# A change to a kernel

A Trainium2 kernel in raw Bass. Each change is traced through the code before it is run; then its result is given, and at the end why.

## The inputs

From the reference program:

~~~python
D_MODEL = 1024
BATCH = 1
SEQ = 1024
DEPTH = 1
DEC_BATCH = 8
DEC_SEQ = 8
PAST_LEN = 1024
PAGE_SIZE = 128
D_MIX = D_MODEL
HEAD_DIM = 64
H_GLA = (3 * D_MIX) // (8 * HEAD_DIM)
GLA_DK = HEAD_DIM // 2
GLA_DV = HEAD_DIM
GLA_LR = 16
GLA_GATE_NORM = 16.0
GLA_CHUNK = 64
GLA_W = H_GLA * GLA_DV
POOL_WIDTH = D_MIX // 4
POOL_WINDOWS = (2, 4, 8, 16)
POOL_GROUP = POOL_WIDTH // 4
POOL_HIST = 16 - 1
H_FOX = (3 * D_MIX) // (8 * HEAD_DIM)
FOX_W = H_FOX * HEAD_DIM
Q_BLOCK = 128
N_META = 16
EPS = 1e-6
SPLIT_SIZES = (H_GLA * GLA_DK, H_GLA * GLA_DK, GLA_W, GLA_LR, GLA_W,
               POOL_WIDTH, POOL_WIDTH,
               FOX_W, FOX_W, FOX_W, H_FOX, FOX_W)
D_IN = sum(SPLIT_SIZES)
SPLIT_IDX = tuple(sum(SPLIT_SIZES[:i + 1]) for i in range(len(SPLIT_SIZES) - 1))
kernel_name = "hymba_gla_pool_fox_step"
_drawn_inputs = setup_inputs
def setup_inputs(seed: int = 0) -> dict:
    key = jax.random.key(seed)
    ks = jax.random.split(key, 24)
    n_pages = PAST_LEN // PAGE_SIZE
    n_used = DEC_BATCH * n_pages
    n_phys = (n_used * 5) // 4
    nrm = jax.random.normal
    page_table = jax.random.permutation(ks[0], n_phys)[:n_used].reshape(DEC_BATCH, n_pages).astype(jnp.int32)
    fox_bias_base = jnp.linspace(1.0, 4.0, H_FOX)[None, :]
    return {
        "x_prompt": nrm(ks[1], (BATCH, SEQ, D_MODEL), jnp.float32),
        "x_sample": nrm(ks[2], (DEC_BATCH, DEC_SEQ, D_MODEL), jnp.float32),
        "cache_fox_k": nrm(ks[3], (DEPTH, n_phys, PAGE_SIZE, H_FOX, HEAD_DIM), jnp.float32),
        "cache_fox_v": nrm(ks[4], (DEPTH, n_phys, PAGE_SIZE, H_FOX, HEAD_DIM), jnp.float32),
        "cache_fox_logf": jax.nn.log_sigmoid(2.0 + 0.5 * nrm(ks[5], (DEPTH, n_phys, PAGE_SIZE, H_FOX), jnp.float32)),
        "state_gla": 0.5 * nrm(ks[6], (DEPTH, DEC_BATCH, H_GLA, GLA_DK, GLA_DV), jnp.float32),
        "state_pool": nrm(ks[7], (DEPTH, DEC_BATCH, POOL_HIST, POOL_WIDTH), jnp.float32),
        "page_table": page_table,
        "meta_tokens": nrm(ks[8], (N_META, D_MODEL), jnp.float32),
        "norm_pre": 1.0 + 0.05 * nrm(ks[9], (DEPTH, D_MODEL), jnp.float32),
        "norm_post": 1.0 + 0.05 * nrm(ks[10], (DEPTH, D_MODEL), jnp.float32),
        "w_in": nrm(ks[11], (DEPTH, D_MODEL, D_IN), jnp.float32) * D_MODEL ** -0.5,
        "gla_w_up": nrm(ks[12], (DEPTH, GLA_LR, H_GLA * GLA_DK), jnp.float32) * GLA_LR ** -0.5,
        "gla_b_gate": 0.1 * nrm(ks[13], (DEPTH, H_GLA * GLA_DK), jnp.float32),
        "gla_norm": 1.0 + 0.05 * nrm(ks[14], (DEPTH, GLA_DV), jnp.float32),
        "pool_w": nrm(ks[15], (DEPTH, 4, POOL_GROUP, POOL_GROUP), jnp.float32) * POOL_GROUP ** -0.5,
        "pool_scale": 1.0 + 0.1 * nrm(ks[16], (DEPTH, POOL_WIDTH), jnp.float32),
        "fox_b_f": fox_bias_base + 0.3 * nrm(ks[17], (DEPTH, H_FOX), jnp.float32),
        "w_out": nrm(ks[18], (DEPTH, D_MIX, D_MODEL), jnp.float32) * D_MIX ** -0.5,
    }
def setup_inputs(seed=0):
    import zlib
    import numpy as np
    out = dict(_drawn_inputs(seed))
    spreads = {}
    factors = {'cache_fox_logf': 3.956}
    for name, (base, spread) in spreads.items():
        noise = np.random.default_rng([zlib.crc32(name.encode()), seed]).standard_normal(out[name].shape)
        drawn = base * np.exp(spread * noise) if base else spread * noise
        out[name] = __import__('jax').numpy.asarray(drawn.astype(out[name].dtype))
    for name, factor in factors.items():
        out[name] = (out[name] * factor).astype(out[name].dtype)
    return out
~~~

## The kernel

This version passes the check below. Parts that the changes do not touch are left out, as marked.

~~~python
from contextlib import ExitStack
import concourse.bass as bass
from concourse import mybir
F32 = mybir.dt.float32
F32R = mybir.dt.float32r
BF16 = mybir.dt.bfloat16
I32 = mybir.dt.int32
ALU = mybir.AluOpType
ACT = mybir.ActivationFunctionType
AX = mybir.AxisListType
P = 128
D = 1024
KT = D // P
SEQ, NMETA = 1024, 16
NB, TS = 8, 8
LP = NMETA + SEQ
NS = NB * TS
NT = LP + NS
TH = NT // 3
NTILE = SEQ // P
# ... lines 21 to 23 left out
PAGE, NPAGE = 128, 8
PAST = PAGE * NPAGE
HIST = 15
CH = 64
# ... lines 28 to 42 left out
CHUNKS += [[(W_FV + P * i, 0, P)] for i in range(3)]
CHUNKS += [[(W_FG + P * i, 0, P)] for i in range(3)]
# ... lines 45 to 71 stand in the diff
    steps = []
    for b in range(NB):
        steps += [("R", ("page_kT", b, g)) for g in range(NPAGE)] + [("S", ("seq", b))]
        if b:
            steps += [("R", (k, b - 1)) for k in ("s_probsT_a", "s_probsT_b", "s_attend", "s_outT")]
# ... lines 77 to 79 left out
    order, given = [], 0
# ... lines 81 to 85 left out
    for n, (j, p) in enumerate(units):
        order += [("S", ("fox", j, 2 * p)), ("S", ("fox", j, 2 * p + 1))]
        mine = []
        if 1 <= n < last:
            upto = round(len(steps) * sum(weight[:n]) / sum(weight))
            mine, given = steps[given:upto], upto
# ... lines 92 to 110 left out
PROJ = [k[1] for k in SUSERS if k[0] == "proj"]
# ... lines 112 to 118 left out
def build(nc, a, o):
    with ExitStack() as ctx:
        def sb(name, shape, dt=F32):
            return ctx.enter_context(nc.sbuf_tensor(name, shape, dt))
        def sem(name):
            return ctx.enter_context(nc.semaphore(name))
        YF = sb("YF", [P, 14 * NT])
        Y = YF[:, 0:8 * NT].rearrange("p (s t) -> p s t", t=NT)
        QK = YF[:, 8 * NT:14 * NT].rearrange("p (s t) -> p s t", t=NT)
        xrows = YF[:, 0:9 * D].rearrange("p (t n) -> p t n", n=D)
        VR = sb("VR", [P, 10, 384])
        ident = sb("ident", [P, P])
# ... lines 131 to 147 left out
        eps = small[:, 13:14]
        one = small[:, 14:15]
        ssq = small[:, 15:24]
# ... lines 151 to 165 left out
        PS = ctx.enter_context(nc.psum_tensor("PS", [P, 8, 512], F32))
        def stage(*tensors):
            with ExitStack() as s:
                return [s.enter_context(nc.sbuf_tensor(n, d, t)) for n, d, t in tensors]
        region_a = ("RA", [P, 6 * NT], F32)
        RA, wr, wh, wl, xh, xl = stage(
# ... lines 172 to 202 left out
        kd_rows = Y[:, 5:7, :].rearrange("p s t -> p (s t)")[:, 0:9 * 192].rearrange("p (b n) -> p b n", n=192)
        kd_meta = QK[0:NMETA, 4, H * P:H * P + 192]
        kd_seq = Y[:, 5:7, :].rearrange("p s t -> p (s t)")[0:NS, 0:NB * 192].rearrange("p (b n) -> p b n", n=192)
        aT = YF[:, 5 * NT + 9 * 192:5 * NT + 9 * 192 + 2 * H * P].rearrange("p (a h t) -> p a h t", a=2, h=H)
        q_heads = [x.rearrange("p (h t) -> p h t", h=H) for x in (QK[:, 4, 0:H * P], q_odd[:, :])]
        gstate_s = QK[:, 5, 0:2 * NB * DV].rearrange("p (g b v) -> p g b v", g=2, b=NB)
# ... lines 209 to 214 stand in the diff
        s_rows = VR[0:96, 9, 0:P]
        nf_d = nc.dram_tensor("minus_F", [NB, H, PAST + TS], F32, kind="Internal").ap()
        d_x = [sem(f"d_x{t}") for t in range(9)]
        d_const, d_poolw = sem("d_const"), sem("d_poolw")
        d_w = [sem("d_w0"), sem("d_w1")]
        d_hist, d_idx, d_lf, d_ptab = sem("d_hist"), sem("d_idx"), sem("d_lf"), sem("d_ptab")
        d_nf, d_fl, d_s0 = sem("d_nf"), sem("d_fl"), sem("d_s0")
        d_out = sem("d_out")
        d_pool_out, d_state_out, d_k_out = sem("d_pool_out"), sem("d_state_out"), sem("d_k_out")
        d_k, d_v = [sem("d_k0"), sem("d_k1")], [sem("d_v0"), sem("d_v1")]
        d_bias = [sem("d_bias0"), sem("d_bias1")]
        d_wo = [sem("d_wo0"), sem("d_wo1")]
        d_post, d_xres, d_y = sem("d_post"), sem("d_xres"), sem("d_y")
        consts_set, pool_step = sem("consts_set"), sem("pool_step")
# ... lines 229 to 234 stand in the diff
        ring_full = sem("ring_full")
        ring_free = [sem("ring_free0"), sem("ring_free1")]
        s_full = sem("s_full")
        s_free = [sem("s_free0"), sem("s_free1")]
        act_step, dve_step = sem("act_step"), sem("dve_step")
        abs_done, ln_done, b_done, e_done, kd_sub, kd_exp = (
            sem("abs_done"), sem("ln_done"), sem("b_done"), sem("e_done"), sem("kd_sub"), sem("kd_exp"))
        zf_done, negF_done, page_scanned, fnew_done = sem("zf_done"), sem("negF_done"), sem("page_scanned"), sem("fnew_done")
        kb_moved = sem("kb_moved")
# ... lines 244 to 250 stand in the diff
        fmax_done = sem("fmax_done")
        wohi_done, wolo_done = sem("wohi_done"), sem("wolo_done")
        yhi_done, ylo_done = sem("yhi_done"), sem("ylo_done")
        zstat_done, z_done, y_done = sem("zstat_done"), sem("z_done"), sem("y_done")
# ... lines 255 to 269 left out
        def thirds(ap):
            return ap.rearrange("p (a t) -> p a t", t=TH)
        def chunk_stored(eng, c):
            eng.wait_ge(in_free[c % 2], c // 2 + 1)
# ... lines 274 to 279 left out
        def s_emptied(eng, user):
            eng.wait_ge(s_free[slot_of(user)], SN[user] + 1)
        def s_ready(eng, user):
            eng.wait_ge(s_full, SF[user] + 1)
# ... lines 284 to 287 left out
        def xcols(t):
            return [(0, P, NMETA + P * t)] if t < NTILE else [(0, NS, LP), (NS, NS + NMETA, 0)]
        def n_of(t):
# ... lines 291 to 298 stand in the diff
            src = ring_ready(eng, key)
            lo, hi = 3 * i, min(3 * i + 3, j + 2)
            full = min(hi, j + 1) - lo
            if full:
                ins = copy(probT[:, u % 2, lo:lo + full, :], src[:, 0:P * full].rearrange("p (b q) -> p b q", q=P))
# ... lines 304 to 309 stand in the diff
        wdst = wr[:, :, :, :]
        w_src = a["w_in"][0].rearrange("(k p) n -> p k n", p=P)
        W_COUNT = []
        for c in range(NCHUNK):
            W_COUNT.append((W_COUNT[c - 2] if c >= 2 else 0) + 16 * len(CHUNKS[c]))
        @block.sync
        def _(sp):
            def load_x(t):
                if t < NTILE:
                    sp.dma_start(xrows[:, t, :], a["x_prompt"][0, P * t:P * t + P, :]).then_inc(d_x[t], 16)
                else:
                    sp.dma_start(xrows[0:NS, t, :], a["x_sample"].rearrange("b t n -> (b t) n")).then_inc(d_x[t], 16)
                    sp.dma_start(xrows[NS:NS + NMETA, t, :], a["meta_tokens"]).then_inc(d_x[t], 16)
            def load_w(c):
                if c == 0:
                    sp.wait_ge(wz, 1)
                if c >= 2:
                    sp.wait_ge(whi_done, c - 1)
                    sp.wait_ge(wlo_done, c - 1)
                for col, at_, n in CHUNKS[c]:
# ... lines 330 to 336 stand in the diff
                    sp.wait_ge(xs_done, 9)
                    sp.wait_ge(xt_full, 9)
                    sp.dma_start(hist_rows, a["state_pool"][0].rearrange("b t c -> (b t) c")).then_inc(d_hist, 16)
                if c == 3:
                    drained(sp, ("logf_rows",))
                    sp.dma_start(o["logf_p"][0, 0, 0:P * NTILE, :].rearrange("(t p) h -> p t h", p=P),
                                 logf_t[:, 0:NTILE, :]).then_inc(d_out, 16)
                    sp.dma_start(o["logf_p"][0, 0, P * NTILE:LP, :], logf_t[0:NMETA, NTILE, :]).then_inc(d_out, 16)
                    sp.dma_start(o["logf_s"][0].rearrange("b t h -> (b t) h"),
                                 logf_t[NMETA:NMETA + NS, NTILE, :]).then_inc(d_out, 16)
# ... lines 347 to 370 left out
                if c == 12:
                    drained(sp, ("state", NCH))
# ... lines 373 to 389 stand in the diff
            def store_rows(which, src, t, done):
                dp, ds = (o["fox_" + which + x].rearrange("z b t h d -> (z b t) (h d)") for x in "ps")
                if t < NTILE:
                    sp.dma_start(dp[P * t:P * t + P], src[:, t, :]).then_inc(done, 16)
                else:
                    sp.dma_start(dp[P * t:LP], src[0:NMETA, t, :]).then_inc(done, 16)
                    sp.dma_start(ds, src[NMETA:NMETA + NS, t, :]).then_inc(done, 16)
# ... lines 397 to 454 left out
        def _(pool):
            g = pool
            n = [0]
            def link(ins):
                n[0] += 1
                ins.then_inc(pool_step, 1)
                g.wait_ge(pool_step, n[0])
# ... lines 462 to 504 left out
            g.memset(one[:, :], 1.0).then_inc(consts_set, 1)
# ... lines 506 to 508 left out
            def w_low(c):
                g.wait_ge(d_w[c % 2], W_COUNT[c])
                g.wait_ge(whi_done, c + 1)
                if c >= 2:
# ... lines 513 to 525 stand in the diff
            link(g.memset(reset[:, 0:1], 0.0))
            link(g.memset(reset[:, NMETA:LP].rearrange("p (c t) -> p c t", t=CH)[:, :, 0:1], 0.0))
            link(g.memset(reset[:, LP:NT].rearrange("p (c t) -> p c t", t=TS)[:, :, 0:1], 0.0))
            g.memset(ones_row, 1.0).then_inc(consts_set, 1)
# ... lines 530 to 536 left out
            g.wait_ge(in_full, NCHUNK)
# ... lines 538 to 540 left out
            g.wait_ge(d_ptab, 16)
# ... lines 542 to 549 stand in the diff
                    page = g.value_load(ptab[0:1, i:i + 1], min_val=0, max_val=a["cache_fox_v"].shape[1] - 1)
                    g.dma_start(pages[u][:, 1, i % NPAGE, :],
                                v_cache[bass.ds(page, 1)].rearrange("a p n -> (a p) n")).then_inc(d_v[u], 16)
                g.dma_start(v_new[:, u, :], VR[NMETA + TS * b:NMETA + TS * b + TS, NTILE, :]).then_inc(d_v[u], 16)
            for k in range(KT):
# ... lines 555 to 557 left out
            for n_, t in enumerate(PROJ):
                g.wait_ge(yhi_done, n_ + 1)
# ... lines 560 to 563 left out
        def _(act):
            n = [0]
            def link(ins):
                n[0] += 1
                ins.then_inc(act_step, 1)
                act.wait_ge(act_step, n[0])
            for dst, src in ((gpre[:, :], a["norm_pre"][0].rearrange("(k p) -> p k", p=P)),
# ... lines 571 to 575 left out
                             (bfox[:, :], a["fox_b_f"][0].rearrange("(p a) -> p a", a=1)),
# ... lines 577 to 599 stand in the diff
                for r0, r1, col in xcols(t):
                    ins = act.activation(xh[:, :, col:col + r1 - r0], xg[:, i % 3, :, r0:r1], ACT.Copy)
                ins.then_inc(xhi_done, 1)
            def w_high(c):
                if c >= NCHUNK:
                    return
                act.wait_ge(d_w[c % 2], W_COUNT[c])
# ... lines 607 to 616 stand in the diff
                if kind == "gate":
# ... lines 618 to 620 left out
                    act.activation(E[0:r, g, TH * t:TH * t + TH], src[0:r, 0:TH], ACT.Identity,
                                   bias=bgate[0:r, g:g + 1]).then_inc(freed(key), 1)
# ... lines 623 to 637 left out
                elif kind == "pool":
                    _, i, q = key
                    col, m = PIECES[q]
# ... lines 641 to 643 left out
                    act.activation(Y[:, 3 + i, col:col + m], src[:, 0:m], ACT.Copy,
                                   scale=pscale[:, i:i + 1]).then_inc(freed(key), 1)
# ... lines 646 to 665 left out
                elif kind == "meansq":
                    _, i, q = key
                    col, m = PIECES[q]
# ... lines 669 to 678 left out
            def store(c):
                src = chunk_psum(c)
                done = in_free[c % 2]
                if c == C_LF:
                    act.wait_ge(in_full, c + 1)
                    act.activation(thirds(glr), src[0:LR], ACT.Copy)
                    act.activation(thirds(logf), src[32:32 + H], ACT.Copy).then_inc(done, 1)
                elif C_PV <= c < C_PV + 2:
                    act.wait_ge(in_full, c + 1)
                    if c == C_PV:
                        act.wait_ge(b_done, 1)
                    else:
                        act.wait_ge(pool_done, 1)
                    act.activation(thirds(pv), src, ACT.Copy).then_inc(done, 1)
                elif c == C_QKB:
                    act.wait_ge(in_full, c + 1)
                    act.activation(thirds(QK[0:64, 4, :]), src[64:P], ACT.Copy).then_inc(kb_moved, 1)
                elif C_FK <= c < C_FK + 3:
                    act.wait_ge(in_full, c + 1)
                    act.activation(thirds(QK[:, c - C_FK, :]), src, ACT.Copy).then_inc(done, 1)
                elif C_FQ <= c < C_FQ + 3:
                    act.wait_ge(in_full, c + 1)
# ... lines 701 to 712 stand in the diff
                        act.wait_ge(d_k_out, 16 * 10)
                    act.activation(thirds(E[:, c - C_FV, :]), src, ACT.Copy).then_inc(done, 1)
            def extra(c):
                if c == 1:
                    act.wait_ge(zf_done, 1)
                    for t in range(3):
                        drained(act, ("gate", 1, t))
                        drained(act, ("gate", 0, t))
                    parts = [(E[:, 0, :], E[:, 2, :]), (E[0:64, 1, :], E[0:64, 3, :]), (logf, ftmp)]
                    for z, t in parts:
                        act.activation(t, z, ACT.Abs).then_inc(abs_done, 1)
                    act.wait_ge(abs_done, 3)
                    for z, t in parts:
# ... lines 726 to 756 stand in the diff
                    act.wait_ge(smax_done, b + 1)
                    act.activation(sprob[:, b % 2, :], sprob[:, b % 2, :], ACT.Exp, bias=nmax[0:96, b % 2:b % 2 + 1],
                                   accum_out=rsum[0:96, b % 2:b % 2 + 1]).then_inc(sexp_done, 1)
                elif user[0] == "fox":
# ... lines 761 to 767 left out
                    act.activation(prob[:, u % 3, 0:m], s_slot(user)[:, 0:m], ACT.Exp,
                                   bias=nmax[:, 2 + u % 2:3 + u % 2],
                                   accum_out=rsum[:, 2 + u % 2:3 + u % 2]).then_inc(s_free[slot_of(user)], 1)
                else:
                    t = user[1]
                    n_ = PROJ.index(t)
# ... lines 774 to 824 left out
        def _(dve):
            n = [0]
            def link(ins):
                n[0] += 1
                ins.then_inc(dve_step, 1)
                dve.wait_ge(dve_step, n[0])
            def x_scale(i):
                t = XORDER[i]
                m = n_of(t)
                dve.wait_ge(rstd_done, i + 1)
                dve.tensor_scalar(xrows[0:m, t, :], xrows[0:m, t, :], ssq[0:m, t:t + 1], None, ALU.mult
# ... lines 836 to 857 stand in the diff
                    dve.wait_ge(ring_full, RI[("out", j - 2)] + 1)
                for g, r, n_ in ((0, P, 4), (1, 64, 2)):
                    ins = dve.tensor_tensor(q_heads[j % 2][0:r, 4 * g:4 * g + n_, 0:m],
                                            E[0:r, g, c0:c0 + m][:, None, :].to_broadcast([r, n_, m]),
                                            head_of[0:r, 0:n_, None].to_broadcast([r, n_, m]), ALU.mult)
# ... lines 863 to 919 left out
            def store(c):
                src = chunk_psum(c)
                done = in_free[c % 2]
                if C_GV <= c < C_GV + 3:
                    dve.wait_ge(in_full, c + 1)
                    dve.tensor_copy(thirds(Y[:, c - C_GV, :]), src).then_inc(done, 1)
                elif c == C_GKA:
                    dve.wait_ge(in_full, c + 1)
                    dve.wait_ge(kd_exp, 2)
                    dve.tensor_tensor(thirds(E[:, 2, :]), thirds(E[:, 2, :]), src, ALU.mult)
                    dve.tensor_tensor(thirds(E[:, 4, :]), thirds(E[:, 4, :]), src, ALU.mult).then_inc(done, 1)
                elif c == C_GQA:
                    dve.wait_ge(in_full, c + 1)
                    dve.scalar_tensor_tensor(out=thirds(E[:, 0, :]), in0=src, scalar=DK ** -0.5,
                                             in1=thirds(E[:, 0, :]), op0=ALU.mult, op1=ALU.mult).then_inc(done, 1)
                elif c == C_QKB:
                    dve.wait_ge(in_full, c + 1)
                    dve.wait_ge(kb_moved, 1)
                    kb = QK[0:64, 4, :]
                    dve.tensor_tensor(E[0:64, 3, :], E[0:64, 3, :], kb, ALU.mult)
# ... lines 940 to 960 stand in the diff
                    drained(dve, ("hist",))
                link(dve.tensor_copy(hx[i][:, :, HIST:HX], pv[:, LP:NT].rearrange("p (b t) -> p b t", t=TS)))
# ... lines 963 to 968 left out
                def add(dst, src, r, w):
# ... lines 970 to 974 left out
                every, low, high = slice(0, P), slice(0, 64), slice(64, P)
# ... lines 976 to 993 left out
            def extra(c):
# ... lines 995 to 997 left out
                if c == 1:
# ... lines 999 to 1006 left out
                    dve.wait_ge(consts_set, 2)
                    for g, r in ((0, P), (1, 64)):
# ... lines 1009 to 1013 left out
                        link(dve.tensor_copy(ebend[0:r, g, 17:25, None],
                                             b[:, LP:NT].rearrange("p (c t) -> p c t", t=TS)[:, :, TS - 1:TS]))
# ... lines 1016 to 1021 stand in the diff
                            b = E[0:r, 4 + g, s:e_].rearrange("p (c t) -> p c t", t=w)
# ... lines 1023 to 1028 stand in the diff
                                                  op1=ALU.subtract))
                    link(dve.tensor_copy(negF[32:32 + H, :], r1))
                    link(dve.tensor_copy(f, negF[32:32 + H, :]))
                    link(dve.tensor_tensor(r1, r1, f, ALU.subtract))
                    dve.tensor_copy(negF[64:64 + H, :], r1).then_inc(negF_done, 1)
                if c == 2:
                    dve.wait_ge(d_lf, 16)
                    for h in range(H):
                        dve.tensor_tensor_scan(page_F[:, h, :], ones_row[:, 0:PAGE], page_lf[:, :, h], 0.0,
                                               ALU.mult, ALU.add).then_inc(page_scanned, 1)
# ... lines 1039 to 1048 left out
                if c == C_PV + 1:
                    dve.wait_ge(d_fl, 16)
# ... lines 1051 to 1057 stand in the diff
                        dve.scalar_tensor_tensor(out=y, in0=y, scalar=gnorm[:, 0:1], in1=E[:, 3 + i, NMETA:NT],
# ... lines 1059 to 1071 stand in the diff
                    r = slice(64 * i, 64 * i + 64)
                    ins = dve.tensor_copy(q_diag[r, p_, :, TS * i:TS * i + TS],
                                          QK[r, 3 + p_, LP:NT].rearrange("p (b t) -> p b t", t=TS))
# ... lines 1075 to 1097 left out
            def finish(user):
# ... lines 1099 to 1112 left out
                else:
                    t = user[1]
                    n_ = PROJ.index(t)
# ... lines 1116 to 1126 left out
            for kind, key in PLAN:
# ... lines 1128 to 1159 left out
                elif key[0] == "s_outT":
                    src = ring_ready(dve, key)
                    c0 = LP + TS * key[1]
# ... lines 1163 to 1168 left out
                elif key[0] == "attend":
                    _, j, p_ = key
                    src = ring_ready(dve, key)
                    y = Y[:, 5 + p_, NMETA + P * j:NMETA + P * j + P]
                    dve.tensor_tensor(y, y, src[:, 0:P], ALU.mult).then_inc(freed(key), 1)
            for user in pending:
                finish(user)
        @block.tensor
# ... lines 1177 to 1192 stand in the diff
                    mh, ml = rhs_of(k)
                    pe.matmul(out, sh, mh, start=(k == 0), stop=False)
# ... lines 1195 to 1210 stand in the diff
                if kind == "gate":
                    _, g, t = key
                    if (g, t) == (0, 0):
                        chunk_stored(pe, C_LF)
# ... lines 1215 to 1225 left out
                elif kind == "v_rows":
                    b = key[1]
                    col, m = GBLOCKS[b]
# ... lines 1229 to 1243 left out
                elif kind == "pool":
                    _, i, q = key
                    col, m = PIECES[q]
# ... lines 1247 to 1249 left out
                elif kind == "kd_rows":
# ... lines 1251 to 1255 left out
                    for n_, b in enumerate((2 * i, 2 * i + 1)):
                        col, m = GBLOCKS[b]
# ... lines 1258 to 1260 left out
                elif kind == "state":
                    c = key[1]
                    b, r0, m = (9, 0, NMETA) if c == 0 else ((c - 1) // 2, CH * ((c - 1) % 2), CH)
# ... lines 1264 to 1274 left out
                elif kind == "scores":
                    j = key[1]
                    pe.wait_ge(qheads_done, j + 1)
                    for i in range(2):
                        c0 = NMETA + P * j + CH * i
# ... lines 1280 to 1303 left out
                elif kind == "sample_out":
                    drained(pe, ("sample_scores",))
                    pe.wait_ge(d_s0, 32)
                    for h in range(H):
                        rows, c0 = slice(64 * (h % 2), 64 * (h % 2) + 64), NS * (h // 2)
# ... lines 1309 to 1322 left out
                elif kind == "meansq":
                    _, i, q = key
                    col, m = PIECES[q]
                    pe.wait_ge(osq_done, i + 1)
                    ins = pe.matmul(out[:, 0:m], block_mean[:, :], E[:, i, col:col + m], start=True, stop=True)
                elif kind in ("k_rows", "fv_rows"):
# ... lines 1329 to 1331 left out
                    if t == 0:
                        chunk_stored(pe, last + 1)
                        chunk_stored(pe, last + 2)
                    m = P if t < NTILE else NMETA + NS
# ... lines 1336 to 1346 stand in the diff
                if g == 0:
                    pe.wait_ge(d_k[b % 2], 16 * NPAGE * (b // 2 + 1))
                for i in range(3):
                    ins = pe.transpose(out[:, P * i:P * i + P], pages[b % 2][:, 0, g, P * i:P * i + P], ident[:, :])
                ins.then_inc(ring_full, 1)
            def sample_scores(user):
# ... lines 1353 to 1367 left out
            def sample_probsT(key):
# ... lines 1369 to 1373 left out
                for g in range(4):
                    c0 = PAGE * (g0 + g)
# ... lines 1376 to 1379 left out
            def sample_attend(key):
# ... lines 1381 to 1386 left out
                for g in range(NPAGE + 1):
                    for p_ in range(3):
                        cols, qs = slice(P * p_, P * p_ + P), slice(16 * p_, 16 * p_ + 16)
# ... lines 1390 to 1400 left out
            def fox_scores(j, p_):
# ... lines 1402 to 1407 left out
                for c0 in range(0, m, 512):
                    c1 = min(c0 + 512, m)
# ... lines 1410 to 1412 left out
                for h, out, rows in heads:
                    for c0 in range(0, m, 512):
                        c1 = min(c0 + 512, m)
# ... lines 1416 to 1422 left out
            def project_out(user):
                t = user[1]
                n_ = PROJ.index(t)
# ... lines 1426 to 1431 left out
                for half in range(2):
                    cols = slice(512 * half, 512 * half + 512)
# ... lines 1434 to 1496 left out
~~~

## The check

Each version is built for the chip and then run in the instruction-level simulator with its race detector on. The run must end, and the outputs must be finite and agree with the reference within bounds. A version can fail by a data race, a semaphore race, a deadlock, NaN or inf, wrong values, a read of memory that it has not written, or a refusal by the build. The simulator fills memory that was never written with NaN and refuses most reads of bytes that still belong to an earlier tile.

## Change 1, to the kernel above

~~~diff
--- before.py
+++ after.py
@@ -45,27 +45,31 @@
 C_LF, C_GV, C_PV, C_GKA, C_GQA, C_QKB = 0, 1, 4, 6, 7, 8
 C_FK, C_FQ, C_GG, C_PG, C_FV, C_FG = 9, 12, 15, 18, 20, 23
 NCHUNK = len(CHUNKS)
+GATES = [*range(C_GG, C_PG + 2), *range(C_FG, NCHUNK)]
 GBLOCKS = [(NMETA + P * j, P) for j in range(NTILE)] + [(LP, NS), (0, NMETA)]
 PIECES = [(NMETA, SLOT), (NMETA + SLOT, SLOT), (NMETA + 2 * SLOT, NT - NMETA - 2 * SLOT)]
 def side_jobs():
     s = {c: [] for c in range(NCHUNK)}
     s[1] = [("gate", g, t) for g in range(2) for t in range(3)]
     s[3] = [("logf_rows",), ("page_prefix",)]
-    s[4] = [("v_rows", b) for b in range(10)] + [("hist",)]
-    s[5] = [("pool_last", 0)] + [("pool", 0, i) for i in range(3)]
-    s[6] = [("pool_last", 1)] + [("pool", 1, i) for i in range(3)]
-    s[9] = [("kd_rows", i) for i in range(5)] + [("state", 0)]
+    s[4] = [("v_rows", b) for b in range(10)] + [("hist",), ("pool_last", 0)]
+    s[5] = [("pool_last", 1)] + [("pool", 0, i) for i in range(3)]
+    s[6] = [("pool", 1, i) for i in range(3)]
+    s[8] = [("kd_rows", i) for i in range(5)] + [("state", 0)]
+    gla = []
+    for j in range(NTILE):
+        if j:
+            gla += [("out", j - 1)]
+        gla += [("scores", j), ("state", 2 * j + 1), ("state", 2 * j + 2)]
+    gla += [("sample_scores",), ("out", 7), ("sample_out",), ("sample_state", 0, 0), ("sample_state", 0, 1),
+            ("sample_state", 1, 0), ("sample_state", 1, 1)]
     for c in range(4):
-        for j in (2 * c, 2 * c + 1):
-            if j:
-                s[9 + c] += [("out", j - 1)]
-            s[9 + c] += [("scores", j), ("state", 2 * j + 1), ("state", 2 * j + 2)]
-    s[13] = [("out", 7), ("sample_scores",), ("sample_out",)]
-    s[13] += [("sample_state", g, i) for g in range(2) for i in range(2)]
-    s[14] = [("meansq", i, q) for i in range(3) for q in range(3)]
-    s[15] = [("k_rows", t) for t in range(9)]
-    s[23] = [("fv_rows", t) for t in range(9)]
+        s[9 + c] = gla[len(gla) * c // 4:len(gla) * (c + 1) // 4]
+    s[13] = [("meansq", i, q) for i in range(3) for q in range(3)]
+    s[14] = [("k_rows", t) for t in range(9)]
+    s[22] = [("fv_rows", t) for t in range(9)]
     return s
+FIRST_STEP = {4: 2, 5: 12, 6: 12}
 SIDE = side_jobs()
 def plan():
     units = [(j, p) for j in range(NTILE) for p in range(3)]
@@ -209,6 +213,7 @@
         k_out = RA[:, 0:9 * 384].rearrange("p (t n) -> p t n", n=384)
         gtmp = [E[:, 4, :], E[:, 5, :]]
         xg = RA[:, 0:3 * D].rearrange("p (a k t) -> p a k t", a=3, k=KT)
+        squares = RA[:, 3 * D:4 * D]
         at = 2 * NPAGE * 384
         sprobT = [sprobT0[:, :, :], RA[:, at:at + 9 * H * TS].rearrange("p (g q) -> p g q", q=H * TS)]
         v_new = q_odd[0:TS, :].rearrange("p (a n) -> p a n", a=2)
@@ -229,6 +234,7 @@
         wz = sem("wz")
         sq_done, rstd_done, xs_done = sem("sq_done"), sem("rstd_done"), sem("xs_done")
         xt_full, xg_done, xhi_done, xlo_done = sem("xt_full"), sem("xg_done"), sem("xhi_done"), sem("xlo_done")
+        xlo_dve = sem("xlo_dve")
         whi_done, wlo_done = sem("whi_done"), sem("wlo_done")
         in_full = sem("in_full")
         in_free = [sem("in_free0"), sem("in_free1")]
@@ -244,7 +250,7 @@
         qheads_done = sem("qheads_done")
         pool_done, kdseq_done, s0_scaled = sem("pool_done"), sem("kdseq_done"), sem("s0_scaled")
         osq_done, orstd_done, o_normed = sem("osq_done"), sem("orstd_done"), sem("o_normed")
-        gexp_done = sem("gexp_done")
+        gexp_done, gated = sem("gexp_done"), sem("gated")
         sbias_zero, fprob_done, srows_zero = sem("sbias_zero"), sem("fprob_done"), sem("srows_zero")
         qdiag_zero, qdiag_done = sem("qdiag_zero"), sem("qdiag_done")
         smax_done, sexp_done, sprob_done = sem("smax_done"), sem("sexp_done"), sem("sprob_done")
@@ -291,8 +297,6 @@
             return P if t < NTILE else NS + NMETA
         def ycol(t):
             return NMETA + P * t if t < NTILE else LP
-        def prev_gate(c):
-            return c - 2 if c != C_FG and c != C_FG + 1 else {C_FG: C_PG + 1, C_FG + 1: C_PG}[c]
         def probsT_drain(eng, key, copy):
             _, j, h, i = key
             u = UI[("fox", j, h)]
@@ -304,6 +308,12 @@
             if hi == j + 2:
                 ins = copy(probT[0:NMETA, u % 2, j + 1, :], src[0:NMETA, P * full:P * full + P])
             ins.then_inc(freed(key), 1)
+        def x_low(eng, i):
+            eng.wait_ge(xhi_done, i + 1)
+            for r0, r1, col in xcols(XORDER[i]):
+                ins = eng.tensor_tensor(xl[:, :, col:col + r1 - r0], xg[:, i % 3, :, r0:r1],
+                                        xh[:, :, col:col + r1 - r0].bitcast(F32), ALU.subtract)
+            return ins
         XORDER = [NTILE] + list(range(NTILE))
         GROUPS = [XORDER[0:3], XORDER[3:6], XORDER[6:9]]
         block = ctx.enter_context(nc.Block())
@@ -330,7 +340,8 @@
                     sp.dma_start(wr[:, c % 2, :, at_:at_ + n], w_src[:, :, col:col + n]).then_inc(d_w[c % 2], 16)
             for i, t in enumerate(XORDER):
                 load_x(t)
-            load_w(0)
+                if i == 3:
+                    load_w(0)
             load_w(1)
             def outputs(c):
                 if c == 1:
@@ -373,17 +384,17 @@
                     for g, n in ((0, 4), (1, 2)):
                         sp.dma_start(o["gla_p"][0, 0, 4 * g:4 * g + n].rearrange("h k v -> (h k) v"),
                                      gstate[0:DK * n, NCH % 3, g, :]).then_inc(d_out, 16)
-                if c == 13:
+                if c == 12:
                     drained(sp, ("sample_state", 1, 1))
                     drained(sp, ("sample_state", 1, 0))
                     for g, n in ((0, 4), (1, 2)):
                         sp.dma_start(o["gla_s"][0, :, 4 * g:4 * g + n].rearrange("b h k v -> (h k) b v"),
                                      gstate_s[0:DK * n, g]).then_inc(d_state_out, 16)
-                if c == 15:
+                if c == 14:
                     for t in range(9):
                         drained(sp, ("k_rows", t))
                         store_rows("k", k_out, t, d_k_out)
-                if c == 23:
+                if c == 22:
                     for t in range(9):
                         drained(sp, ("fv_rows", t))
                         store_rows("v", VR, t, d_out)
@@ -513,13 +524,9 @@
                     g.wait_ge(in_full, c - 1)
                 g.tensor_tensor(wl[:, c % 2], wr[:, c % 2], wh[:, c % 2].bitcast(F32), ALU.subtract
                                 ).then_inc(wlo_done, 1)
-            for i, t in enumerate(XORDER):
-                g.wait_ge(xhi_done, i + 1)
-                for r0, r1, col in xcols(t):
-                    ins = g.tensor_tensor(xl[:, :, col:col + r1 - r0], xg[:, i % 3, :, r0:r1],
-                                          xh[:, :, col:col + r1 - r0].bitcast(F32), ALU.subtract)
-                ins.then_inc(xlo_done, 1)
-                if i == 4:
+            for i in range(0, 9, 2):
+                x_low(g, i).then_inc(xlo_done, 1)
+                if i == 2:
                     w_low(0)
             g.wait_ge(xt_full, 9)
             link(g.memset(reset, 1.0))
@@ -542,8 +549,7 @@
             for b in range(NB):
                 u = b % 2
                 if b < 2:
-                    chunk_stored(g, NCHUNK - 1)
-                    chunk_stored(g, NCHUNK - 2)
+                    g.wait_ge(gated, len(GATES))
                 else:
                     drained(g, ("s_attend", b - 2))
                 for i in range(NPAGE * b, NPAGE * b + NPAGE):
@@ -577,23 +583,12 @@
                              (w_up[:, :], a["gla_w_up"][0])):
                 with nc.allow_non_contiguous_dma(reason="small vectors, one value per partition"):
                     act.dma_start(dst, src).then_inc(d_const, 16)
-            act.wait_ge(wz, 1)
-            act.wait_ge(consts_set, 1)
-            done = 0
-            for grp in GROUPS:
-                for t in grp:
-                    act.wait_ge(d_x[t], 16 if t < NTILE else 32)
-                    m = n_of(t)
-                    act.activation(xg[0:m, 0, :, :].rearrange("p k t -> p (k t)"), xrows[0:m, t, :], ACT.Square,
-                                   accum_out=ssq[0:m, t:t + 1]).then_inc(sq_done, 1)
-                    done += 1
-                    act.wait_ge(sq_done, done)
-                for t in grp:
-                    m = n_of(t)
-                    link(act.activation(ssq[0:m, t:t + 1], ssq[0:m, t:t + 1], ACT.Ln, bias=eps[0:m, :], scale=1.0 / D))
-                for t in grp:
-                    m = n_of(t)
-                    act.activation(ssq[0:m, t:t + 1], ssq[0:m, t:t + 1], ACT.Exp, scale=-0.5).then_inc(rstd_done, 1)
+            def x_squares(t):
+                act.wait_ge(d_x[t], 16 if t < NTILE else 32)
+                m = n_of(t)
+                act.activation(squares[0:m, :], xrows[0:m, t, :], ACT.Square,
+                               accum_out=ssq[0:m, t:t + 1]).then_inc(sq_done, 1)
+                act.wait_ge(sq_done, XORDER.index(t) + 1)
             def x_high(i):
                 t = XORDER[i]
                 act.wait_ge(xg_done, i + 1)
@@ -607,10 +602,22 @@
                 if c >= 2:
                     act.wait_ge(in_full, c - 1)
                 act.activation(wh[:, c % 2], wr[:, c % 2], ACT.Copy).then_inc(whi_done, 1)
-            for i in range(9):
+            act.wait_ge(wz, 1)
+            for n_, grp in enumerate(GROUPS):
+                for k, t in enumerate(grp):
+                    x_squares(t)
+                    if n_:
+                        x_high(3 * (n_ - 1) + k)
+                if n_ == 1:
+                    w_high(0)
+                for t in grp:
+                    m = n_of(t)
+                    link(act.activation(ssq[0:m, t:t + 1], ssq[0:m, t:t + 1], ACT.Ln, bias=eps[0:m, :], scale=1.0 / D))
+                for t in grp:
+                    m = n_of(t)
+                    act.activation(ssq[0:m, t:t + 1], ssq[0:m, t:t + 1], ACT.Exp, scale=-0.5).then_inc(rstd_done, 1)
+            for i in range(6, 9):
                 x_high(i)
-                if i == 2:
-                    w_high(0)
             w_high(1)
             def drain(key):
                 kind = key[0]
@@ -701,12 +708,12 @@
                     if c == C_FQ + 2:
                         act.wait_ge(d_state_out, 32)
                     act.activation(thirds(QK[:, 3 + c - C_FQ, :]), src, ACT.Copy, scale=HD ** -0.5).then_inc(done, 1)
-                elif C_GG <= c < C_PG + 2 or c >= C_FG:
+                elif c in GATES:
                     act.wait_ge(in_full, c + 1)
                     act.wait_ge(o_normed, 3)
                     if c >= C_GG + 2:
-                        chunk_stored(act, prev_gate(c))
-                    act.activation(thirds(gtmp[c % 2]), src, ACT.Exp, scale=-1.0).then_inc(gexp_done, 1)
+                        act.wait_ge(gated, GATES.index(c) - 1)
+                    act.activation(thirds(gtmp[GATES.index(c) % 2]), src, ACT.Exp, scale=-1.0).then_inc(gexp_done, 1)
                 elif C_FV <= c < C_FV + 3:
                     act.wait_ge(in_full, c + 1)
                     if c == C_FV:
@@ -726,31 +733,33 @@
                         link(act.activation(t, t, ACT.Exp, scale=-1.0))
                     for (z, t), r in zip(parts, (P, 64, H)):
                         act.activation(t, t, ACT.Ln, bias=one[0:r, :]).then_inc(ln_done, 1)
+                if c == 2:
                     act.wait_ge(b_done, 1)
                     for g, r in ((0, P), (1, 64)):
                         act.activation(E[0:r, g, :], E[0:r, 4 + g, :], ACT.Exp, scale=GATE)
                         act.activation(E[0:r, 2 + g, :], E[0:r, 4 + g, :], ACT.Exp, scale=-GATE).then_inc(e_done, 1)
+                if c == 3:
                     act.wait_ge(kd_sub, 1)
                     for g, r in ((0, P), (1, 64)):
                         act.activation(E[0:r, 4 + g, :], E[0:r, 4 + g, :], ACT.Exp, scale=GATE)
                         act.activation(ebend[0:r, g, :], ebend[0:r, g, :], ACT.Exp, scale=GATE).then_inc(kd_exp, 1)
-                if c == 13:
+                if c == 12:
                     drained(act, ("sample_out",))
                     drained(act, ("out", 7))
                     for i in range(3):
                         act.activation(E[:, i, NMETA:NT], Y[:, i, NMETA:NT], ACT.Square).then_inc(osq_done, 1)
-                if c == 14:
+                if c == 13:
                     for q in range(3):
                         drained(act, ("meansq", 2, q))
                     for i in range(3):
                         act.activation(E[:, 3 + i, NMETA:NT], E[:, 3 + i, NMETA:NT], ACT.Exp,
                                        scale=-0.5).then_inc(orstd_done, 1)
             for c in range(1, NCHUNK + 1):
+                store(c - 1)
+                w_high(c + 1)
                 for key in SIDE[c - 1]:
                     drain(key)
                 extra(c - 1)
-                w_high(c + 1)
-                store(c - 1)
             def softmax_exp(user):
                 if user[0] == "seq":
                     b = user[1]
@@ -836,22 +845,26 @@
                                   ).then_inc(xs_done, 1)
             def x_pre(i):
                 m = n_of(XORDER[i])
-                u = 2 * i % 8
+                u = 4 + 2 * (i % 2)
                 dve.wait_ge(xt_full, i + 1)
                 if i >= 3:
-                    dve.wait_ge(xlo_done, i - 2)
-                else:
-                    dve.wait_ge(sq_done, 9)
+                    if i % 2:
+                        dve.wait_ge(xlo_done, (i - 3) // 2 + 1)
+                    else:
+                        dve.wait_ge(xlo_dve, (i - 4) // 2 + 1)
                 src = PS[:, u:u + 2, :].rearrange("p b (k t) -> p (b k) t", t=P)[:, :, 0:m]
                 dve.tensor_tensor(xg[:, i % 3, :, 0:m], src, gpre[:, :, None].to_broadcast([P, KT, m]), ALU.mult
                                   ).then_inc(xg_done, 1)
             dve.wait_ge(d_const, 16 * 8)
-            for i in range(2):
-                x_scale(i)
+            x_scale(0)
             for i in range(9):
-                if i + 2 < 9:
-                    x_scale(i + 2)
+                if i % 3 < 2:
+                    x_scale(i + 1)
                 x_pre(i)
+                if i % 3 == 2 and i + 1 < 9:
+                    x_scale(i + 1)
+                if i % 2 == 0 and i:
+                    x_low(dve, i - 1).then_inc(xlo_dve, 1)
             def split_heads(j):
                 c0, m = GBLOCKS[j]
                 if j >= 2:
@@ -940,21 +953,26 @@
                     dve.tensor_tensor(E[0:64, 5, :], E[0:64, 5, :], kb, ALU.mult)
                     dve.scalar_tensor_tensor(out=thirds(E[0:64, 1, :]), in0=src[0:64], scalar=DK ** -0.5,
                                              in1=thirds(E[0:64, 1, :]), op0=ALU.mult, op1=ALU.mult).then_inc(done, 1)
-                elif C_GG <= c < C_PG + 2 or c >= C_FG:
-                    gates = [x for x in range(NCHUNK) if C_GG <= x < C_PG + 2 or x >= C_FG]
-                    g = gtmp[c % 2]
-                    dve.wait_ge(gexp_done, gates.index(c) + 1)
-                    link(dve.tensor_scalar(g, g, 1.0, None, ALU.add))
-                    link(dve.reciprocal(g, g))
+                elif c in GATES:
+                    g = gtmp[GATES.index(c) % 2]
+                    dve.wait_ge(gexp_done, GATES.index(c) + 1)
                     if c < C_FG:
                         y = Y[:, c - C_GG, NMETA:NT]
-                        link(dve.tensor_tensor(thirds(g), src, thirds(g), ALU.mult))
                         if c >= C_PG:
                             drained(dve, ("pool", 1, 2))
                             drained(dve, ("pool", 1, 1))
-                        dve.tensor_tensor(y, y, g[:, NMETA:NT], ALU.mult).then_inc(done, 1)
+                        for t in range(3):
+                            c0, c1 = max(TH * t, NMETA), TH * t + TH
+                            yt = Y[:, c - C_GG, c0:c1]
+                            ins = dve.tensor_tensor(yt, yt, src[:, t, c0 - TH * t:], ALU.mult)
                     else:
-                        dve.tensor_tensor(thirds(Y[:, 5 + c - C_FG, :]), src, thirds(g), ALU.mult).then_inc(done, 1)
+                        y, g = Y[:, 5 + c - C_FG, :], g
+                        ins = dve.tensor_copy(thirds(y), src)
+                    ins.then_inc(done, 1)
+                    link(dve.tensor_scalar(g, g, 1.0, None, ALU.add))
+                    link(dve.reciprocal(g, g))
+                    chunk_stored(dve, c)
+                    dve.tensor_tensor(y, y, g if c >= C_FG else g[:, NMETA:NT], ALU.mult).then_inc(gated, 1)
             def pool_windows(i):
                 chunk_stored(dve, C_PV + i)
                 if i == 0:
@@ -1016,6 +1034,7 @@
                     dve.tensor_tensor_scan(f_sum[:, :], reset[0:H, LP:NT], logf[:, LP:NT], 0.0, ALU.mult, ALU.add
                                            ).then_inc(b_done, 1)
                     link(dve.tensor_tensor_scan(fcum[:, 0:LP], ones_row[0:H, :], logf[:, 0:LP], 0.0, ALU.mult, ALU.add))
+                if c == 2:
                     dve.wait_ge(e_done, 2)
                     for g, r in ((0, P), (1, 64)):
                         for s, e_, c0, c1, w in ((0, NMETA, 0, 1, NMETA), (NMETA, LP, 1, 17, CH), (LP, NT, 17, 25, TS)):
@@ -1023,6 +1042,7 @@
                             ins = dve.tensor_tensor(b, ebend[0:r, g, c0:c1, None].to_broadcast([r, c1 - c0, w]), b,
                                                     ALU.subtract)
                     ins.then_inc(kd_sub, 1)
+                if c == 3:
                     f, r1 = fcum[:, 0:LP], ftmp[:, 0:LP]
                     link(dve.tensor_scalar(negF[0:H, :], f, -1.0, None, ALU.mult))
                     link(dve.scalar_tensor_tensor(out=r1, in0=f, scalar=-1.0, in1=negF[0:H, :], op0=ALU.mult,
@@ -1051,7 +1071,7 @@
                     fs = f_sum[:, :].rearrange("h (b t) -> h b t", t=TS)
                     dve.tensor_tensor(fs, f_last[:, :, None].to_broadcast([H, NB, TS]), fs, ALU.subtract
                                       ).then_inc(fnew_done, 1)
-                if c == 14:
+                if c == 13:
                     dve.wait_ge(orstd_done, 3)
                     for i in range(3):
                         y = Y[:, i, NMETA:NT]
@@ -1059,13 +1079,11 @@
                                                  op0=ALU.mult, op1=ALU.mult).then_inc(o_normed, 1)
                     dve.wait_ge(o_normed, 3)
             for c in range(1, NCHUNK + 1):
+                store(c - 1)
                 for key in SIDE[c - 1]:
                     drain(key)
-                if c - 1 in (1, 14):
-                    extra(c - 1)
-                store(c - 1)
-                if c - 1 not in (1, 14):
-                    extra(c - 1)
+                extra(c - 1)
+            dve.wait_ge(gated, len(GATES))
             dve.wait_ge(qdiag_zero, 1)
             for p_ in range(3):
                 for i in range(2):
@@ -1177,16 +1195,6 @@
         def _(pe):
             pe.wait_ge(consts_set, 1)
             pe.wait_ge(d_const, 16 * 8)
-            for i, t in enumerate(XORDER):
-                u = 2 * i % 8
-                m = n_of(t)
-                pe.wait_ge(xs_done, i + 1)
-                if i >= 4:
-                    pe.wait_ge(xg_done, i - 3)
-                for k in range(KT):
-                    ins = pe.transpose(PS[:, u + k // 4, P * (k % 4):P * (k % 4) + m],
-                                       xrows[0:m, t, P * k:P * k + P], ident[0:m, 0:m])
-                ins.then_inc(xt_full, 1)
             def product(out, parts, rhs_of):
                 for k in range(KT):
                     sh, sl = parts(k)
@@ -1195,16 +1203,44 @@
                     pe.matmul(out, sh, ml, start=False, stop=False)
                     ins = pe.matmul(out, sl, mh, start=False, stop=(k == KT - 1))
                 return ins
+            def x_transposes(i):
+                t = XORDER[i]
+                u = 4 + 2 * (i % 2)
+                m = n_of(t)
+                pe.wait_ge(xs_done, i + 1)
+                if i >= 2:
+                    pe.wait_ge(xg_done, i - 1)
+                for k in range(KT):
+                    ins = pe.transpose(PS[:, u + k // 4, P * (k % 4):P * (k % 4) + m],
+                                       xrows[0:m, t, P * k:P * k + P], ident[0:m, 0:m])
+                ins.then_inc(xt_full, 1)
             def project_in(c):
                 pe.wait_ge(wlo_done, c + 1)
                 pe.wait_ge(whi_done, c + 1)
                 if c >= 2:
                     chunk_stored(pe, c - 2)
+                if c == 1:
+                    pe.wait_ge(xg_done, 9)
+                jobs = SIDE[c - 1] if c else []
+                steps, first, given = 3 * KT, FIRST_STEP.get(c - 1, 3), 0
                 for t in range(3):
+                    if c == 0:
+                        pe.wait_ge(xlo_done, (2, 4, 5)[t])
+                        pe.wait_ge(xlo_dve, (2, 3, 4)[t])
                     cols = slice(TH * t, TH * t + TH)
-                    ins = product(PS[:, 3 * (c % 2) + t, 0:TH], lambda k: (wh[:, c % 2, k, :], wl[:, c % 2, k, :]),
-                                  lambda k: (xh[:, k, cols], xl[:, k, cols]))
-                ins.then_inc(in_full, 1)
+                    out = PS[:, 3 * (c % 2) + t, 0:TH]
+                    for k in range(KT):
+                        high, low = wh[:, c % 2, k, :], wl[:, c % 2, k, :]
+                        pe.matmul(out, high, xh[:, k, cols], start=(k == 0), stop=False)
+                        pe.matmul(out, high, xl[:, k, cols], start=False, stop=False)
+                        ins = pe.matmul(out, low, xh[:, k, cols], start=False, stop=(k == KT - 1))
+                        if (t, k) == (2, KT - 1):
+                            ins.then_inc(in_full, 1)
+                        step = KT * t + k + 1
+                        upto = max(0, len(jobs) * (step - first) // (steps - first)) if step > first else 0
+                        for key in jobs[given:upto]:
+                            side(key)
+                        given = max(given, upto)
             def side(key):
                 kind = key[0]
                 out = ring_take(pe, key)
@@ -1336,11 +1372,10 @@
                     for i in range(3):
                         ins = pe.transpose(out[0:m, P * i:P * i + P], src[:, i, P * t:P * t + m], ident[:, :])
                 ins.then_inc(ring_full, 1)
-            pe.wait_ge(xlo_done, 9)
+            for i in range(9):
+                x_transposes(i)
             for c in range(NCHUNK):
                 project_in(c)
-                for key in SIDE[c]:
-                    side(key)
             def page_kT(key):
                 _, b, g = key
                 out = ring_take(pe, key)
~~~

### Trace

1. Hunks in order.
- Plan: `GATES` added. `pool_last`, `kd_rows`, the GLA jobs, `meansq`, `k_rows` and `fv_rows` move one chunk earlier. `FIRST_STEP` is new.
- `squares` = RA[:, 3072:4096]. Semaphores `xlo_dve` and `gated` are new.
- sp: `load_w(0)` moves earlier, outputs 13/15/23 become 12/14/22.
- Pool: `x_low` for even i only. The page loads wait on `gated`.
- ACT: x phase interleaved, `consts_set` wait gone. Exp of gates uses `gtmp[index % 2]`. Extras are split, and the store comes before the drains.
- DVE: odd `x_low`, banks 4..7, gate sequence rewritten, extras moved, store first.
- PE: x transposes use two bank pairs. Side jobs of chunk c-1 go inside `project_in(c)`.

2. x split. `range(0, 9, 2)` gives Pool i = 0,2,4,6,8, five increments of `xlo_done`. DVE at i = 2,4,6,8 runs `x_low(dve, i - 1)`, so 1,3,5,7, four of `xlo_dve`. XORDER is 8,0..7. Third 0, columns 0..367, needs meta and tiles 0..2, that is i = 0..3: 2 and 2. Third 1, up to 735, needs tile 5, i = 6: 4 and 3. Third 2: 5 and 4. These equal `(2, 4, 5)` and `(2, 3, 4)`.

3. Is xg slot i%3 reused too early? x_pre(3) waits `xlo_done` 1, which is i=0. x_pre(4) waits `xlo_dve` 1, which is i=1. x_pre(5) waits 2, which is i=2. x_pre(7) waits 3, which is i=4, and x_pre(8) waits `xlo_dve` 3, which is i=5. Every slot has its reader finished. `squares` begins at 3072, just past xg, and 4096 lies within 6*1104 = 6624, so dropping `sq_done` 9 is sound.

4. Can the x phase lock? ACT group 0 gives rstd 1..3. DVE runs scale 0, scale 1, pre 0, scale 2, pre 1, pre 2, then scale 3. ACT's x_high(2) needs `xg_done` 3, issued before DVE waits rstd 4. ACT then does `w_high(0)`, whose weights sp issues after the fourth x load. x_low(1) on DVE needs `xhi_done` 2, already given by group 1. In group 2, x_high(5) needs x_pre(5), which precedes scale 6. Pool's `w_low(0)` follows i=2, so x_pre(5), needing `xlo_done` 2, is not behind it. The last, x_low(7), needs `xhi_done` 8 from the closing loop. No cycle.

5. Banks. Transposes use 4+2*(i%2), and i waits `xg_done` i-1, so x_pre(i-2) has read the pair. Chunk 0 takes 0..2, and chunk 1 takes 3..5 only after `xg_done` 9. Side jobs begin in `project_in(2)`, since SIDE[0] is empty. The ring and slot banks are left out. Side jobs between matmuls of an open group leave its bits alone if their banks differ; the Trainium skill limits a `first_mm` clear to its own bank.

6. ACT drops `act.wait_ge(consts_set, 1)` yet still reads `bias=eps[0:m, :]` in the first Ln. Who orders eps? What remains is `act.wait_ge(wz, 1)`. The eps memset and the increment of `wz` are both in left-out lines. If `wz` follows a linked eps memset on Pool, the read is ordered; if `wz` comes first, nothing printed orders it. This stays open. The front wait on `wz` is not needed by the squares, which suggests that it carries something for this phase.

7. Gates. index(c) runs 0..7 for 15..19, 23..25. ACT for c >= 17 waits `gated` >= index-1, so index 2 waits 1, meaning gate 0 has finished with gtmp 0; index 5 (chunk 23) waits 4, gate 3, slot 1. DVE waits `gexp_done`, so the Exp read of the banks is past. The last of three multiplies (or the copy) increments `done`. `link` orders the add and reciprocal on g, and `chunk_stored(dve, c)` waits before y is read again. Thirds: c0 = 16, 368, 736, and `src[:, t, c0 - TH * t:]` has 352, 368, 368 columns, matching yt. The product y*src*sigmoid is right, and for FG src*sigmoid over all columns.

8. Page loads. V half of an RA page covers 3072..6143, overlapping gtmp at 4416..6623 if pages are laid there, as `at` suggests. Pool waits all eight `gated`. A K half would end at 3072, below gtmp. The sp lines that load K are left out.

9. Job counts. At step 24, `len(jobs) * (24 - first) // (24 - first)` gives all jobs. gla has 31+7 = 38 entries, cut at 9, 19, 28, 38; the sample states end in s[12], matching `if c == 12`. sample_scores now precedes out 7; out 6 at entry 27 comes earlier, so a reuse of the even aT half and of q_heads[0] follows its PE reader.

10. Store before drain: cycles? ACT store(5) needs `pool_done` 1, from DVE pool_windows(0), which needs chunk 4 stored and hist, in s[4]. pool_last 0 is now in s[4], before pv is overwritten. PE runs pool_last 1 in `project_in(6)` after step 12, needing store(5), whose `in_full` 6 is already given. ACT store(14) needs `d_state_out` 32, from s[12] jobs inside `project_in(13)`. store(13) overwrites QK slot 4 only after extra(12) drained sample_out. No loop appears.

11. Does pool_windows(1) overwrite what pool 0 reads? It formerly followed ACT's drain of pool 0; now the printed lines show it following only store(5). `hx[i]` is per i, but the final pooled buffer is left out. Open, not shown faulty.

12. Extras: e_done, kd_sub and kd_exp pass between both engines from c = 2 and 3 in matching order, and GKA at 6 waits `kd_exp` 2. negF in extra(3) uses fcum and ftmp; pv at chunk 4 still waits `b_done`. k_rows and fv_rows keep chunk waits 10/11 and 21/22 before their reads, and E is rewritten behind `d_k_out`.

13. Weighing: the printed counts, slots and waits all close. The riskiest access is eps in the first Ln, kept only by `act.wait_ge(wz, 1)`, with pooled buffers second; both rest on unseen lines, and a miss there would be a data race. No printed line shows a fault, so the forecast is a pass with moderate confidence.

Verdict before the run: it passes the check (chance of passing: 61 in 100).

### Result

The version passed the check.

## Why change 1 passed

A near version failed with a data race:

~~~text
RaceCondition: Single-core race (core 0)
WRITE(RA) without proper synchronization with prior op READ(RA) which is DVE instruction #206, but this WRITE is only synchronized with DVE instructions through #203.
Prior Instruction I-3611 : DVE TensorTensor wait:S[in_free1]>=10 out=[dt.float32@YF_set+4432:[[15456, 128], [1, 1088]]] in=[dt.float32@YF_set+4432:[[15456, 128], [1, 1088]], dt.float32@RA_set+5536:[[6624, 128], [1, 1088]]] op=AluOpType.mult  update:S[gated]++1
[cut]
~~~

From that version to this one:

~~~diff
--- before.py
+++ after.py
@@ -714,5 +714,5 @@
                     if c >= C_GG + 2:
                         act.wait_ge(gated, GATES.index(c) - 1)
-                    act.activation(thirds(gtmp[c % 2]), src, ACT.Exp, scale=-1.0).then_inc(gexp_done, 1)
+                    act.activation(thirds(gtmp[GATES.index(c) % 2]), src, ACT.Exp, scale=-1.0).then_inc(gexp_done, 1)
                 elif C_FV <= c < C_FV + 3:
                     act.wait_ge(in_full, c + 1)
@@ -955,5 +955,5 @@
                                              in1=thirds(E[0:64, 1, :]), op0=ALU.mult, op1=ALU.mult).then_inc(done, 1)
                 elif c in GATES:
-                    g = gtmp[c % 2]
+                    g = gtmp[GATES.index(c) % 2]
                     dve.wait_ge(gexp_done, GATES.index(c) + 1)
                     if c < C_FG:
~~~

The two scratch tiles `gtmp` are shared by eight gates, `GATES` = 15..19 and 23..25. ACT's Exp for a gate waits only for `gated` >= `GATES.index(c) - 1`, so the gate just before it may still be running. That is safe only if neighbouring gates use different tiles, as `gtmp[GATES.index(c) % 2]` ensures: gate 5 (chunk 23) takes tile 1, last used by gate 3, and waits for 4.

The near version used `gtmp[c % 2]`. Chunks 19 and 23 are both odd and are gates 4 and 5, so chunk 23's Exp waited for gates 0..3 and overwrote tile 1 while gate 4 could still read it. The message fits: the read at RA+5536 is 5*1104+16, tile 1; the output at YF+4432 is 4*1104+16, chunk 19's slot; `S[in_free1]>=10` is 19//2+1. The write is not named; it is likely that Exp. #203 is likely the third multiply that releases the banks, three before #206.

The starting kernel also used `gtmp[c % 2]`, protected by `prev_gate`, which made chunk 23 wait for chunk 19. The deciding rule comes from the code's counts; the message gives the read that was overtaken, and the repair, which changes only the choice of tile, passed.

On a chip. No chip run of this version is shown, and a pass in the simulator leaves that open.

The trace in hindsight. The forecast was right. Step 7 decided it: it computed that chunk 23 "waits 4, gate 3, slot 1", which is the pairing that the near version breaks. One detail of step 1 is false: the GLA jobs do not all move one chunk earlier. Those of `s[13]` move to `s[12]` and the rest are cut anew over `s[9]` to `s[12]`, so many keep their chunk, as `("scores", 0)` does in `s[9]`; the forecast did not rest on it.

Steps 5, 6, 8, 11 and 12 rested partly on left-out lines: ring banks, the eps memset and `wz`, page placement, pooled buffers, `last` in the row transposes. Step 6's remark that the wait on `wz` "suggests that it carries something" is a guess. The simulator run settles eps and the pooled buffers for the checker only. Step 13 ranked eps as riskiest, although the tile parity was the place with a near failure.

To carry over. When a wait on the user just before is replaced by a count that lags by one user, check that the buffer index follows the same ordinal as the count, above all where the numbering has a gap.
